# A change to a kernel

A Trainium2 kernel in raw Bass. Each change is traced through the code before it is run; then its result is given, and at the end why.

## The inputs

From the reference program:

~~~python
D_MODEL = 1024
BATCH = 1
SEQ = 256
DEPTH = 2
MEM_LEN = 256
GRID_W = 64
CHUNK = 128
Q_BLOCK = 128
EPS = 1e-6
GM_GROUPS = 4
GM_GROUP_DIM = 128
GM_WIDTH = GM_GROUPS * GM_GROUP_DIM
HEAD_DIM = 64
N_Q_HEADS = 8
N_KV_HEADS = 2
Q_PER_KV = N_Q_HEADS // N_KV_HEADS
ATT_WIDTH = N_Q_HEADS * HEAD_DIM
KV_WIDTH = N_KV_HEADS * HEAD_DIM
ROPE_THETA = 10000.0
MIX_WIDTH = GM_WIDTH + ATT_WIDTH
IN_WIDTH = 2 * GM_WIDTH + ATT_WIDTH + 2 * KV_WIDTH
SPLITS = (GM_WIDTH, 2 * GM_WIDTH, 2 * GM_WIDTH + ATT_WIDTH, 2 * GM_WIDTH + ATT_WIDTH + KV_WIDTH)
X_HEADS = 4
X_HEAD_DIM = D_MODEL // X_HEADS
N_EXPERTS = 16
EC_FACTOR = 2
EXPERT_FF = 1024
RWKV_HEADS = 8
RWKV_HEAD_DIM = 64
RWKV_DIM = RWKV_HEADS * RWKV_HEAD_DIM
DECAY_LORA = 64
ICLR_LORA = 64
GATE_LORA = 128
LNX_EPS = 64e-5
MLA_HEADS = 8
QK_NOPE_DIM = 64
QK_ROPE_DIM = 32
V_HEAD_DIM = 64
Q_LORA_RANK = 256
KV_LORA_RANK = 128
NEG_INF = -1e30
FFN_DIM = 2816
CONV_WIDTH = 3
NORM_EPS = 1e-6
MAX_POS_OFFSET = 1024
def setup_inputs(seed=0):
    out = dict(first_inputs(seed))
    for name, value in second_inputs(seed + 1).items():
        if name != "x":
            out[name + "_2"] = value
    return out
def setup_inputs(seed=0):
    import zlib
    import numpy as np
    out = dict(_drawn_inputs(seed))
    spreads = {}
    factors = {'xattn_norm_g': 4.088,
     'attn_norm_2': 2.767,
     'iclr_base_2': 2.971,
     'lnx_w_2': 6.483,
     'lnx_b_2': 6.608,
     'q_norm_2': 8.0,
     'kv_norm_2': 7.12,
     'conv_b_2': 3.676,
     'final_norm_2': 7.883,
     'ffn_norm_2': 2.969}
    for name, (base, spread) in spreads.items():
        noise = np.random.default_rng([zlib.crc32(name.encode()), seed]).standard_normal(out[name].shape)
        drawn = base * np.exp(spread * noise) if base else spread * noise
        out[name] = jnp.asarray(drawn.astype(out[name].dtype))
    for name, factor in factors.items():
        out[name] = (out[name] * factor).astype(out[name].dtype)
    return out
~~~

## The kernel

This version passes the check below. Parts that the changes do not touch are left out, as marked.

~~~python
import math
import numpy as np
import concourse.bass as bass
from concourse import mybir
from concourse.alu_op_type import AluOpType as ALU
F32 = mybir.dt.float32
F32R = mybir.dt.float32r
I32 = mybir.dt.int32
U32 = mybir.dt.uint32
ACT = mybir.ActivationFunctionType
AX = mybir.AxisListType
P = 128
# ... lines 13 to 34 left out
FFN = 2816
NF = FFN // P
NUP = NF // 2
# ... lines 38 to 57 left out
NDN = -(-NF // 4)
PLAN2, LANDED2, HELD2 = ring_plan(
    [(s, 1) for s in (0, 1, 2, 3)] + [(4, 3)] + [(s, 1) for s in (0, 1, 2, 3, 0, 1, 2, 3)] +
    [((4 + i) % SLOTS, 2) for i in range(NUP)] + [((4 + NUP + i) % SLOTS, 1) for i in range(NDN)])
H_OUT2, HALVES2 = 8, 12
W_IN2, W_LAT, W_GATES, W_ORW, W_OMLA, W_OUT2, W_UP, W_DN = 0, 4, 5, 9, 10, 11, 13, 13 + NUP
CONST_COLS = {}
def _const_layout():
    at = 0
# ... lines 67 to 78 left out
        at, width = CONST_COLS[name]
# ... lines 80 to 110 left out
    cols, at = {}, 0
# ... lines 112 to 115 left out
PAR1, SOON1 = _layout((("mix_g", 8), ("x_g", 8), ("ffn_g", 8), ("branch_g", 8), ("b_s", GM_G), ("router", KD * E)))
PAR2, SOON2 = _layout((("attn_g", 8), ("ffn_g", 8), ("mu", 14), ("decay_base", 4), ("iclr_base", 4), ("k_k", 4),
                       ("k_a", 4), ("r_k", 4), ("lnx_w", 4), ("lnx_b", 4), ("q_g", 2), ("kv_g", 1), ("conv_w", 3 * NF),
                       ("conv_b", NF)))
# ... lines 120 to 155 left out
def group(name, pre=(), first=(), mid=(), second=(), post=()):
    GROUPS[name] = (pre, first, mid, second, post)
group("mem", pre=[("mem_loaded", 16 * NT)])
group("tables", pre=[("tables_loaded", 48)])
group("x", pre=[("x_loaded", 16)])
group("soon", pre=[("soon0_loaded", 16)], first=[("soon1_loaded", 16)], second=[("soon2_loaded", 16)])
group("soon_set", first=[("par1_set", 1)], second=[("par2_set", 1)])
group("late", first=[("late1_loaded", 16)], second=[("late2_loaded", 16)])
group("fin", mid=[("fin1_loaded", 16)], post=[("fin2_loaded", 16)])
group("store", post=[("out_stored", 32)])
group("norm_sq", pre=[("m_sq", 2)], first=[("h1_sq", 2), ("v_sq", 2), ("br_sq", 4), ("h2_sq", 2), ("h3_sq", 2)],
      mid=[("f1_sq", 2)], second=[("n1_sq", 2), ("l_sq", 4), ("n2_sq", 2)], post=[("f2_sq", 2)])
group("norm_rstd", pre=[("m_rstd", 1)],
      first=[("h1_rstd", 1), ("v_rstd", 1), ("qk_rstd", 1), ("br_rstd", 1), ("h2_rstd", 1), ("h3_rstd", 1)],
      mid=[("f1_rstd", 1)], second=[("n1_rstd", 1), ("l_rstd", 1), ("n2_rstd", 1)],
      post=[("f2_rstd", 1)])
group("norm_mean", pre=[("m_mean", 1)],
      first=[("h1_mean", 1), ("v_mean", 1), ("qk_mean", 1), ("br_mean", 1), ("h2_mean", 1), ("h3_mean", 1)],
      mid=[("f1_mean", 1)], second=[("n1_mean", 1), ("l_mean", 1), ("n2_mean", 1)],
      post=[("f2_mean", 1)])
group("norm_xn", pre=[("m_xn", 2)], first=[("h1_xn", 2), ("v_norm", 2), ("br_xn", 4), ("h2_xn", 2), ("h3_xn", 2)],
      second=[("n1_xn", 2), ("l_norm", 4), ("n2_xn", 2)])
group("norm_T", pre=[("m_T", 4)], first=[("h1_T", 4), ("br_T", 4), ("h2_T", 4), ("h3_T", 4)],
      second=[("n1_T", 4), ("l_T", 2), ("n2_T", 4)])
group("norm_cols_a", pre=[("m_cols_a", 4)], first=[("h1_cols_a", KD), ("br_cols_a", KD), ("h2_cols_a", KD), ("h3_cols_a", 4)],
      second=[("n1_cols_a", KD), ("l_cols", 3), ("n2_cols_a", KD)])
group("norm_cols_d", pre=[("m_cols_d", 4)], first=[("h1_cols_d", KD), ("br_cols_d", KD), ("h2_cols_d", KD), ("h3_cols_d", 4)],
      second=[("n1_cols_d", KD), ("n1_whole", 1), ("n2_cols_d", KD)])
group("mix_pe", first=[("uv_full", 4), ("qkv_full", 4), ("mix_full", 2), ("qk_T", 3)])
group("mix_act", first=[("uv_gelu", 4), ("q_cols", 2)])
group("mix_dve", first=[("qkv_rows", 4), ("qk_ss", 1), ("qk_rot", 1), ("k_cols", 1), ("gm_rows", 2 * GM_G)])
group("gqa_pe_scores", first=[("sc_full", 2)], second=[("s2_full", 3)])
group("gqa_pe_turn", first=[("pT_full", 8)], second=[("p2_T", 6)])
group("gqa_pe_out", first=[("at_full", 2)], second=[("o2_full", 2)])
group("gqa_act_exp", first=[("sc_exp", 2 * NQ)], second=[("s2_exp", 2 * MH)])
group("gqa_act_cols", first=[("pT_a", 4)], second=[("p2_cols_a", 3)])
group("gqa_dve_max", first=[("sc_max", 2)], second=[("s2_max", 3)])
group("gqa_dve_cols", first=[("pT_d", 4)], second=[("p2_cols_d", 3)])
group("mla_dve_rows", second=[("p2_rows", 3)])
group("gqa_dve_out", first=[("at_rows", 2)], second=[("o2_cols", 2)])
group("res_pe", first=[("out1_full", 4), ("out2_full", 4)], second=[("out3_full", 4), ("down_full", 4)])
group("res_dve", pre=[("x_start", 2)], first=[("x_mixed", 4), ("x_attended", 4), ("x_routed", 4)],
      mid=[("x_first", 2)], second=[("h_mixed", 4), ("h_ffn", 4)], post=[("y_final", 2)])
group("mem_pe", first=[("xq_full", 4), ("xv0_full", 2), ("xs_full", 2), ("xv1_full", 2), ("xpT_full", 4), ("xo_full", 4)])
group("mem_act", first=[("xq_cols", 4), ("xv0_rows", 2), ("xs_exp", NT * XH), ("xv1_rows", 2), ("xpT_a", 2), ("xo_cols_a", 4)])
group("memk_pe", first=[("xk_full", 4)])
group("memk_act", first=[("xk_cols", 4)])
group("mem_dve", first=[("xs_max", 2), ("xp_rows", 2), ("xpT_d", 2), ("xo_cols_d", 4)])
group("route_pe", first=[("router_full", 2), ("aff_T", 1), ("top_T", 1)])
group("route_act", first=[("router_exp", 2)])
group("route_dve", first=[("router_max", 1), ("aff_rows", 1), ("top_found", 1), ("onehot", 3)])
for n in ("tok_full", "gu_full", "gu_T", "acc_full", "tok_cols", "hid_cols", "pick", "gu_rows", "gate_silu",
          "dn_rows_a", "dn_rows_d"):
    group(n, first=[(n, E)])
group("dn_full", first=[("dn_full", 2 * E)])
group("rope_dve", pre=[("rope_ang", 1)])
group("rope_act", pre=[("rope_set", 2)])
for n, c in (("rw_full", 7), ("kk_full", 2), ("lat_full", 2), ("lora_full", 4), ("kk_root", 2), ("kk_sq", 1), ("kk_unit", 1), ("zeroed", 2), ("lat_rows", 2)):
    group(n, second=[(n, c)])
group("rw_act", second=[("rw_scaled", 14), ("lora_in", 1), ("lora_sig", 8), ("decays", 3)])
group("rw_dve", second=[("mu_set", 1), ("rw_cols", 14), ("log_w", 1), ("log_c", 4), ("c_less", 1)])
for n, c in (("pair_in", 5), ("tok_T", 2), ("tok_d", 2), ("tok_a", 1), ("prod_full", 3), ("prod_masked", 7), ("inv_full", 11),
             ("inv_a", 4), ("inv_d", 7), ("u_full", 1), ("u_rows", 1), ("wu_full", 1), ("wu_rows", 1), ("gh_full", 1),
             ("gh_set", 4), ("q_full", 1), ("q_set", 1), ("state_full", NCH - 2), ("state_set", NCH - 2), ("y_full", 1),
             ("y_cols", 1), ("gates_full", 2), ("gates_sig", 2)):
    group(n, second=[(n, c * PAIRS)])
group("gn_pe", second=[("gn_full", 2), ("bonus_full", 2), ("var_full", 2), ("gateup_full", 2)])
group("gn_act", second=[("gateup_in", 1), ("gn_sq", 2), ("mask_set", 2), ("gn_root", 2)])
group("gn_dve", second=[("y_mid", 2), ("bonus_in", 1), ("bonus_read", 1), ("ya_cols", 2)])
group("mla_pe", second=[("q2_full", 4), ("kv2_full", 4), ("qk2_T", 8), ("br2_full", 8), ("merged_T", 4), ("out3_half", 1), ("up_full", 2 * NUP), ("dn_half", NF // 2 - 1)])
group("half_pe", first=[("half_used", 5)])
group("parts_hi", first=[("w1_hi", HALVES1)], second=[("w2_hi", HALVES2), ("w_hi", 2 * NUP + NF // 2)])
group("parts_lo", first=[("w1_lo", HALVES1)], second=[("w2_lo", HALVES2), ("w_lo", 2 * NUP + NF // 2)])
group("mla_act", second=[("q2_rows", 4), ("kv2_rows", 8), ("qk2_cols_a", 4), ("merged_cols_a", 4)])
group("mla_dve", second=[("qk2_rot", 1), ("qk2_cols_d", 4), ("merged", 4), ("merged_cols_d", 4)])
group("ffn_base", second=[("up_base", 2 * NUP)])
group("ffn_gelu", second=[("up_gelu", NUP)])
group("ffn_conv", second=[("up_conv", NUP)])
group("ffn_act", second=[("up_act", NUP)])
class Signals:
    def __init__(self, nc, ctx):
        self.of = {}
        for name, phases in GROUPS.items():
            sem = ctx.enter_context(nc.semaphore(name))
            base = 0
            for i, phase in enumerate(phases):
                per, at = sum(n for _, n in phase), 0
                for signal, n in phase:
                    assert signal not in self.of, signal
                    self.of[signal] = (sem, base, per, at, n)
                    at += n
                base += per * (L if i in (1, 3) else 1)
    def __call__(self, signal):
        return self.of[signal][0]
    def at(self, signal, l, k=None):
        sem, base, per, at, n = self.of[signal]
        k = n if k is None else k
        return sem, l * per + (base + at) + k
    def prev(self, signal, l):
        sem, base, per, at, n = self.of[signal]
        assert at + n == per and base > 0
        return sem, l * per + base
class Memory:
    def __init__(self, nc):
        self.nc = nc
def allocate(nc, ctx):
    m = Memory(nc)
    def sb(name, *shape, dt=F32):
        return ctx.enter_context(nc.sbuf_tensor(name, [P, *shape], dt))
    ring_at = -(-nc.sbuf_base // 32) * 32
    m.ring = sb("ring", SLOTS, SLAB)
    m.x = sb("x", NT, D)
    m.xn = sb("xn", NT, D)
    hT_at = -(-nc.sbuf_base // 32) * 32
    m.hT = sb("hT", KD, T)
    m.con = sb("con", NCONST)
    m.par = sb("par", NPAR)
    m.soon = sb("soon", SOON)
    m.mem_g = sb("mem_g", KD)
    m.stat = sb("stat", 256)
    m.cs2 = sb("cs2", 2, NT, PE_D // 2)
    area_at = -(-nc.sbuf_base // 32) * 32
    m.area = sb("area", AREA)
    m.top_i = sb("top_i", CAP, dt=U32)
    m.pos_i = sb("pos_i", NT, dt=I32)
    m.ps = ctx.enter_context(nc.psum_tensor("ps", [P, 8, BANK], F32))
    m.landed = [ctx.enter_context(nc.semaphore(f"slab_landed{s}")) for s in range(SLOTS)]
    m.free = [ctx.enter_context(nc.semaphore(f"slab_free{s}")) for s in range(SLOTS)]
    m.s = Signals(nc, ctx)
    m.at, m.prev = m.s.at, m.s.prev
    def const(name):
        at, width = CONST_COLS[name]
        return m.con[:, at:at + width]
    m.const = const
    m.ident = const("ident")
    def par(cols, name):
        at, width = cols[name]
        return m.par[:, at:at + width]
    m.par1 = lambda name: par(PAR1, name)
    m.par2 = lambda name: par(PAR2, name)
# ... lines 296 to 315 left out
    m.merged = view(NT, 2 * GM_W)
# ... lines 317 to 329 left out
    m.R, m.K, m.V = view(PAIRS, T, at=0), view(PAIRS, T), view(PAIRS, T)
# ... lines 331 to 335 left out
    flat = m.xn[:, :, :].rearrange("p t d -> p (t d)")
# ... lines 337 to 344 left out
    m.G, m.S = view(NCH, P), view(NCH - 2, P)
# ... lines 346 to 352 left out
    m.kmT = m.xn[:, :, :].rearrange("p t (h b) -> p (t h) b", b=T)
    m.pm = (view(MH, P, at=after_lat + 2 * PAIRS * T), m.hT[:, :, :])
    m.pmT = m.xn[:, :, :].rearrange("p t (h k b) -> p (t h) k b", k=2, b=P)
# ... lines 356 to 359 left out
    m.cb = view(2, 2, T, at=2 * NF * T)
    def over(name, base, at, *shape):
        return nc.alloc_sbuf_tensor_at(name, [P, *shape], F32R, offset=base + 4 * at)
    m.act_hi, m.act_lo = over("act_hi", area_at, 0, NF, T), over("act_lo", area_at, NF * T, NF, T)
    m.hi = over("slab_hi", area_at, 12288, 2, SLAB // 2)
    m.hT_hi1 = over("hT_hi1", area_at, 10240, KD, T)
    m.hT_hi = over("hT_hi", area_at, 16384, KD, T)
# ... lines 367 to 369 left out
    m.hT_lo = over("hT_lo", hT_at, 0, KD, T)
# ... lines 371 to 380 left out
def act_high_columns(m, act, dst, gain, full, base, done, banks=range(4)):
    for b in banks:
        act.wait_ge(full, base + b + 1)
        for k in (2 * b, 2 * b + 1):
            m.nc.scalar.activation(dst[:, k, :], m.ps[:, b, (k % 2) * T:(k % 2 + 1) * T], ACT.Copy,
                                   scale=gain[:, k:k + 1]).then_inc(done, 1)
def dve_low_columns(m, dve, lo, hi, gain, high_done, base, done, banks=range(4)):
    for b in banks:
        dve.wait_ge(high_done, base + 2 * b + 2)
        for k in (2 * b, 2 * b + 1):
            m.nc.vector.scalar_tensor_tensor(lo[:, k, :], m.ps[:, b, (k % 2) * T:(k % 2 + 1) * T], gain[:, k:k + 1],
                                             hi[:, k, :], ALU.mult, ALU.subtract).then_inc(done, 1)
# ... lines 393 to 401 left out
def pe_columns(m, src, full, banks=range(4)):
    for b in banks:
        for k in range(2):
            for t in range(NT):
                ins = m.nc.tensor.transpose(m.ps[:, b, k * T + t * P:k * T + (t + 1) * P],
                                            src[:, t, (2 * b + k) * P:(2 * b + k + 1) * P], m.ident)
        ins.then_inc(full, 1)
# ... lines 409 to 445 left out
def scalar_start(m, act):
    for t in range(NT):
        act.wait_ge(*m.at("mem_loaded", 0))
        act_squares(m, act, [m.mem_rows[:, t, :]], [m.xn[:, t, :]], [m.stat[:, t:t + 1]], D ** -0.5, m.s("m_sq"))
    act_columns(m, act, m.memT, m.mem_g, *m.at("m_T", 0, 0), m.s("m_cols_a"))
def gpsimd_rstd(m, pool, l, name, squares, c, width, eps):
    at = CONST_COLS["eps"][0] + eps
# ... lines 453 to 461 left out
def vector_start(m, dve):
    dve.wait_ge(*m.at("m_rstd", 0))
    dve_scale_rows(m, m.xn, m.mem_rows, m.stat[:, 64:66], m.s("m_xn"))
# ... lines 465 to 468 left out
def tensor_start(m, pe):
    pe.wait_ge(*m.at("m_xn", 0))
    pe_columns(m, m.xn, m.s("m_T"))
# ... lines 472 to 514 left out
    at = buffer * size if first == W_IN1 else 0
    return first + i, m.hi[:, buffer], m.ring_lo[:, slot, at:at + size], m.ring[:, slot, at:at + size]
def tensor_first(m, pe, l):
    nc, ps, at = m.nc, m.ps, m.at
# ... lines 519 to 528 left out
    def columns_of(src, ready, T_full, a, dcols):
        pe.wait_ge(*at(ready, l))
        pe_columns(m, src, m.s(T_full))
# ... lines 532 to 550 left out
    columns = (m.hT_hi1, m.hT_lo)
# ... lines 552 to 568 left out
    pe_columns(m, m.xn, m.s("h1_T"))
# ... lines 570 to 642 left out
    pe_columns(m, m.xn, m.s("br_T"))
# ... lines 644 to 647 left out
    pe_columns(m, m.xn, m.s("h2_T"), range(3))
    pe.wait_ge(*at("xk_cols", l))
    pe_columns(m, m.xn, m.s("h2_T"), (3,))
# ... lines 651 to 702 left out
def tensor_experts(m, pe, l, release, free_released, columns_of):
    nc, ps, at = m.nc, m.ps, m.at
    mm = nc.tensor.matmul
    columns_of(m.xn, "h3_xn", "h3_T", "h3_cols_a", "h3_cols_d")
# ... lines 707 to 729 left out
    with pe.Fori(0, E) as e:
# ... lines 731 to 733 left out
        for k in range(KD):
            for t in range(NT):
                ins = mm(ps[:, 0, k * CAP:(k + 1) * CAP], m.xn[:, t, k * P:(k + 1) * P], m.onehot[:, t, bass.ds(e * CAP, CAP)],
# ... lines 737 to 771 left out
def norm_squares(m, act, x_ready, done):
    sem, count = x_ready
    for t in range(NT):
        act.wait_ge(sem, count - (NT - 1 - t))
        act_squares(m, act, [m.x[:, t, :]], [m.xn[:, t, :]], [m.stat[:, t:t + 1]], D ** -0.5, done)
# ... lines 777 to 781 left out
def scalar_first(m, act, l):
    nc, ps, at, s = m.nc, m.ps, m.at, m.s
# ... lines 784 to 798 left out
    act_high_columns(m, act, m.hT_hi1, m.par1("mix_g"), *at("h1_T", l, 0), s("h1_cols_a"))
# ... lines 800 to 806 left out
    act_squares(m, act, [m.vg[:, t, :] for t in range(NT)], [m.xn[:, t, 0:GM_W] for t in range(NT)],
# ... lines 808 to 828 left out
    for t in range(NT):
        act.wait_ge(*at("at_rows", l, t + 1))
        for br in range(2):
            part = slice(br * GM_W, (br + 1) * GM_W)
            go(m.xn[:, t, part], m.merged[:, t, part], ACT.Square, scale=GM_W ** -0.5,
# ... lines 834 to 836 left out
    act_high_columns(m, act, m.hT_hi1, m.par1("branch_g"), *at("br_T", l, 0), s("br_cols_a"), (0, 1))
    split(H_OUT + 1, "br_xn")
    act_high_columns(m, act, m.hT_hi1, m.par1("branch_g"), *at("br_T", l, 0), s("br_cols_a"), (2, 3))
# ... lines 840 to 845 left out
    act_high_columns(m, act, m.hT_hi1, m.par1("x_g"), *at("h2_T", l, 0), s("h2_cols_a"))
# ... lines 847 to 873 left out
    act_columns(m, act, m.hT, m.par1("ffn_g"), *at("h3_T", l, 0), s("h3_cols_a"))
# ... lines 875 to 887 left out
    at, s = m.at, m.s
# ... lines 889 to 906 left out
def vector_norm(m, dve, l, name, gain):
    dve.wait_ge(*m.at(name + "_rstd", l))
    dve_scale_rows(m, m.xn, m.x, m.stat[:, 64:66], m.s(name + "_xn"))
    dve_columns(m, dve, m.hT, gain, *m.at(name + "_T", l, 0), m.s(name + "_cols_d"))
def vector_parts(m, dve, l):
# ... lines 912 to 914 left out
    def high_norm(name, gain, q, by_half):
        dve.wait_ge(*m.at(name + "_rstd", l))
        dve_scale_rows(m, m.xn, m.x, m.stat[:, 64:66], m.s(name + "_xn"))
        split(q)
        for half in range(2):
            if half and by_half:
                split(q + 1)
            dve_low_columns(m, dve, m.hT_lo, m.hT_hi1, gain, *m.at(name + "_cols_a", l, 0), m.s(name + "_cols_d"),
# ... lines 923 to 935 left out
def vector_mix(m, dve, l):
    v, ps, at, s = m.nc.vector, m.ps, m.at, m.s
# ... lines 938 to 988 left out
    for t in range(NT):
        dve.wait_ge(*at("mix_full", l, t + 1))
        for g in range(GM_G):
            part = slice(g * P, (g + 1) * P)
            v.scalar_tensor_tensor(m.merged[:, t, part], ps[:, 4 + t, part], m.par1("b_s")[:, g:g + 1], m.ug[:, t, part],
# ... lines 994 to 1000 left out
    for t in range(NT):
# ... lines 1002 to 1012 left out
        v.tensor_tensor(m.merged[:, t, GM_W:].rearrange("p (h d) -> p h d", d=HD),
                        ps[:, 4 * t, :].rearrange("p (h d) -> p h d", d=HD), bc(inv, HD), ALU.mult).then_inc(s("at_rows"), 1)
    dve.wait_ge(*at("br_rstd", l))
    for t in range(NT):
        for br in range(2):
            part = slice(br * GM_W, (br + 1) * GM_W)
            c = 70 + 2 * t + br
            v.tensor_scalar(m.xn[:, t, part], m.merged[:, t, part], m.stat[:, c:c + 1], None, ALU.mult).then_inc(s("br_xn"), 1)
    for half in range(2):
        split(H_OUT + half)
        dve_low_columns(m, dve, m.hT_lo, m.hT_hi1, m.par1("branch_g"), *at("br_cols_a", l, 0), s("br_cols_d"), (2 * half, 2 * half + 1))
# ... lines 1024 to 1026 left out
def vector_memory(m, dve, l):
    v, ps, at, s = m.nc.vector, m.ps, m.at, m.s
# ... lines 1029 to 1047 left out
    for b in range(4):
        dve.wait_ge(*at("xo_cols_a", l, b + 1))
        two_k = slice(2 * b, 2 * b + 2)
        v.tensor_tensor(m.hT_lo[:, two_k, :], two(ps[:, b, :]), m.hT_hi1[:, two_k, :], ALU.subtract).then_inc(s("xo_cols_d"), 1)
# ... lines 1052 to 1054 left out
def vector_route(m, dve, l):
    v, ps, at, s = m.nc.vector, m.ps, m.at, m.s
    vector_norm(m, dve, l, "h3", m.par1("ffn_g"))
# ... lines 1058 to 1090 left out
def vector_experts(m, dve, l):
    v, ps, at, s = m.nc.vector, m.ps, m.at, m.s
    up = ps[:, 0, :].rearrange("p (c n) -> p c n", n=P)[:, :, 2 * CAP:]
    with dve.Fori(0, E) as e:
        n = e + l * E + 1
        dve.wait_ge(s("tok_full"), n)
        v.tensor_tensor(m.tokT, ps[:, 0, 0:KD * CAP].rearrange("p (k c) -> p k c", c=CAP), bc(m.par1("ffn_g"), CAP), ALU.mult)\
# ... lines 1098 to 1120 left out
def sync_second(m, sp, l):
# ... lines 1122 to 1147 left out
    for j in range(NUP):
        i = W_UP + j
        free(i)
        if j == 1:
            sp.wait_ge(*m.at("merged", l))
# ... lines 1153 to 1155 left out
    for j in range(NDN):
        whole(W_DN + j, "w_ffn_down_2", 0, k=min(4, NF - 4 * j), n=D, k0=4 * j)
# ... lines 1158 to 1168 left out
def tensor_second(m, pe, l):
    nc, ps, at, s = m.nc, m.ps, m.at, m.s
# ... lines 1171 to 1188 left out
    def norm_columns(name):
        pe.wait_ge(*at(name + "_xn", l))
        pe_columns(m, m.xn, s(name + "_T"))
# ... lines 1192 to 1202 left out
                first, ins = exact(m, half_bank(m, (4, 5, 6, 7, 0, 1, 2)[q], c), [a[:, k, c * P:(c + 1) * P] for a in w],
                                   [a[:, k, :] for a in columns], k == 0, k == KD - 1)
                free_released(first)
        ins.then_inc(s("rw_full"), 1)
        if q % 2:
            release.append(W_IN2 + q // 2)
        if q == 5:
            pe.wait_ge(*at("kk_sq", l))
            for b in range(2):
                mm(ps[:, 6 + b, :], m.const("head_sum"), m.sq[:, 2 * b:2 * b + 2, :], start=True, stop=True)\
                    .then_inc(s("kk_full"), 1)
    keys = lat_slab(m)[0]
    landed(W_LAT)
    pe.wait_ge(*at("rw_cols", l, 2))
    w = parts(H_OUT2 - 1)
    pe.wait_ge(*at("n1_whole", l))
    for t in range(NT):
        tokens = slice(t * P, (t + 1) * P)
        for k in range(KD):
            first, ins = exact(m, ps[:, 3 + t, 0:QL], [a[:, k, tokens] for a in columns], [a[:, k, :] for a in w],
                               k == 0, k == KD - 1)
            free_released(first)
        if t == NT - 1:
            release.append(W_IN2 + 3)
        for k in range(KD):
            ins = mm(ps[:, 3 + t, QL:LAT], m.hT[:, k, tokens], keys[:, k, :], start=k == 0, stop=k == KD - 1)
            if k == 0:
                free_released(ins)
        ins.then_inc(s("lat_full"), 1)
        if t == 0:
            pe.wait_ge(*at("late2_loaded", l))
            pe.wait_ge(*at("kk_root", l))
            pe.wait_ge(*at("lora_in", l))
            pe.wait_ge(*at("rw_cols", l, 13))
            up = m.par2("lora_up")
            for b in range(4):
                rows = slice(64 * (b // 2), 64 * (b // 2) + 64)
                for i in range(2):
                    tile = 2 * (b % 2) + i
                    ins = mm(half_bank(m, (5, 6, 7, 0)[b], i), up[rows, tile * P:(tile + 1) * P], m.wa[rows, :],
                             start=True, stop=True)
                ins.then_inc(s("lora_full"), 1)
    landed(W_GATES)
    pe.wait_ge(*at("lora_sig", l, 4))
    for step in gate_steps(m, 0, 0):
        step()
    with pe.Fori(0, PAIRS - 1) as p:
        tensor_pair(m, pe, l, p, landed)
    tensor_pair(m, pe, l, PAIRS - 1, landed, last=True)
    release += [W_GATES + j for j in range(4)]
    tensor_mla(m, pe, l, used, free_released)
    pe.wait_ge(*at("o2_cols", l))
    for j, src in ((1, m.o2T), (0, m.yaT)):
        if j == 0:
            pe.wait_ge(*at("ya_cols", l))
        w = weights((W_ORW, W_OMLA)[j], 4, D)
        for i in range(4):
            nh, t = i // 2, i % 2
            for k in range(4):
                ins = mm(ps[:, 4 * j + i, :], src[:, k, t * P:(t + 1) * P], w[:, k, nh * BANK:(nh + 1) * BANK],
                         start=k == 0, stop=k == 3)
                if k == 0:
# ... lines 1265 to 1276 stand in the diff
            for k in range(KD // 2):
                first, ins = exact(m, ps[:, 4 + 2 * nh + t, :], [a[:, kh * KD // 2 + k, t * P:(t + 1) * P] for a in columns],
                                   [a[:, k, :] for a in w], kh == 0 and k == 0, kh == 1 and k == KD // 2 - 1)
                free_released(first)
            if kh == 1:
                ins.then_inc(s("out3_full"), 1)
        if j == 0:
            ins.then_inc(s("out3_half"), 1)
        elif kh == 1:
            release.append(W_OUT2 + nh)
    norm_columns("n2")
    for j in range(NUP):
        if j >= 4:
            pe.wait_ge(*at("up_act", l, j - 3))
        for g in range(2):
            q = 2 * j + g
            pe.wait_ge(*at("w_lo", l, q + 1))
            w = [a.rearrange("p (k n) -> p k n", k=KD) for a in ffn_half(m, q)[:2]]
            for c in range(2):
                for k in range(KD):
                    first, ins = exact(m, half_bank(m, (2 * j + g) % 8, c), [a[:, k, c * P:(c + 1) * P] for a in w],
                                       [a[:, k, :] for a in columns], k == 0, k == KD - 1)
                    free_released(first)
            ins.then_inc(s("up_full"), 1)
        release.append(W_UP + j)
    pe.wait_ge(*at("up_act", l))
    for r in range(NF // 2):
        q = 2 * NUP + r
        pe.wait_ge(*at("w_lo", l, q + 1))
        w = [a.rearrange("p (k n) -> p k n", k=2) for a in ffn_half(m, q)[:2]]
        for b in range(4):
            nh, t = b // 2, b % 2
            for i in range(2):
                k = 2 * r + i
                first, ins = exact(m, ps[:, 4 + b, :], [a[:, k, t * P:(t + 1) * P] for a in (m.act_hi, m.act_lo)],
                                   [a[:, i, nh * BANK:(nh + 1) * BANK] for a in w], k == 0, k == NF - 1)
                free_released(first)
            if r == NF // 2 - 1:
                ins.then_inc(s("down_full"), 1)
        if r < NF // 2 - 1:
            ins.then_inc(s("dn_half"), 1)
            if r % 2:
                release.append(W_DN + r // 2)
    mm(ps[:, 0, 0:32], m.ident, m.ident[:, 0:32], start=True, stop=True).then_inc(used(W_DN + NDN - 1), 1)
def half2(m, q):
    if q >= H_OUT2:
        slot, half = PLAN2[W_OUT2 + (q - H_OUT2) // 2].slot, slice(q % 2 * (SLAB // 2), (q % 2 + 1) * (SLAB // 2))
        return m.hi[:, q % 2], m.ring_lo[:, slot, half], m.ring[:, slot, half]
    slot, half = PLAN2[W_IN2 + q // 2].slot, slice(q % 2 * T, (q % 2 + 1) * T)
    cut = lambda a: a[:, slot, :].rearrange("p (k n) -> p k n", k=KD)[:, :, half]
    return m.hi[:, q % 2].rearrange("p (k n) -> p k n", k=KD), cut(m.ring_lo), cut(m.ring)
def ffn_half(m, q):
    i = W_UP + q // 2
    half = slice(q % 2 * (SLAB // 2), (q % 2 + 1) * (SLAB // 2))
    slot = PLAN2[i].slot
    return m.hi[:, q % 2, :], m.ring_lo[:, slot, half], m.ring[:, slot, half]
def half_bank(m, b, i):
    return m.ps[:, b, i * T:(i + 1) * T]
def gate_steps(m, j, t):
    def step(k):
        ins = m.nc.tensor.matmul(m.ps[:, 6 + t, :], m.hT[:, k, t * P:(t + 1) * P],
                                 m.ring[:, bass.ds(j, 1), k * BANK:(k + 1) * BANK].rearrange("p o n -> p (o n)"),
# ... lines 1339 to 1343 left out
    nc, ps, s = m.nc, m.ps, m.s
# ... lines 1345 to 1457 left out
def tensor_mla(m, pe, l, used, free_released):
    nc, ps, at, s = m.nc, m.ps, m.at, m.s
# ... lines 1460 to 1476 left out
    for i in range(8):
# ... lines 1478 to 1482 left out
        if i < 4:
# ... lines 1484 to 1486 left out
            ins.then_inc(s("q2_full"), 1)
        else:
            c0 = (i % 2) * BANK
            mm(out, m.latT[:, 2, t * P:(t + 1) * P], kv_up[:, 0, c0:c0 + BANK], start=True, stop=True).then_inc(s("kv2_full"), 1)
# ... lines 1491 to 1496 left out
    for b in range(8):
# ... lines 1498 to 1510 left out
        ins.then_inc(s("qk2_T"), 1)
# ... lines 1512 to 1543 left out
    up = m.par2("gate_up")
# ... lines 1545 to 1563 left out
def scalar_second(m, act, l):
    nc, ps, at, s = m.nc, m.ps, m.at, m.s
# ... lines 1566 to 1580 left out
    act_high_columns(m, act, m.n1_hi, m.par2("attn_g"), *at("n1_T", l, 0), s("n1_cols_a"))
# ... lines 1582 to 1597 left out
    for b in range(4):
        act.wait_ge(*at("lora_full", l, b + 1))
        for i in range(2):
            tile = 2 * (b % 2) + i
            go((m.LW, m.A)[b // 2][:, tile, :], half_bank(m, (5, 6, 7, 0)[b], i), ACT.Sigmoid,
               bias=m.par2(("decay_base", "iclr_base")[b // 2])[:, tile:tile + 1]).then_inc(s("lora_sig"), 1)
    for t in range(NT):
        act.wait_ge(*at("lat_full", l, t + 1))
        go(m.lat[:, t, :], ps[:, 3 + t, 0:LAT], ACT.Copy).then_inc(s("lat_rows"), 1)
    zero = m.const("scan")[:, 0:1].unsqueeze(2).to_broadcast([P, NCH, P])
    go(m.G, zero, ACT.Copy).then_inc(s("zeroed"), 1)
    act.wait_ge(*at("kk_unit", l))
    go(m.H, zero, ACT.Copy).then_inc(s("zeroed"), 1)
    act.wait_ge(*at("c_less", l))
    go(m.LW, m.LW, ACT.Exp).then_inc(s("decays"), 1)
    go(m.E1, m.C, ACT.Exp).then_inc(s("decays"), 1)
    act.wait_ge(*at("decays", l, 2))
    go(m.C, m.C, ACT.Exp, scale=-1.0).then_inc(s("decays"), 1)
    act.wait_ge(*at("lat_rows", l))
    junk = m.S.rearrange("p n b -> p (n b)")
    for t in range(NT):
        for i, part in enumerate((slice(0, QL), slice(QL, QL + KVL))):
            n = part.stop - part.start
            go(junk[:, t * (QL + KVL) + part.start:t * (QL + KVL) + part.stop], m.lat[:, t, part], ACT.Square,
               scale=n ** -0.5, accum_out=col(10 + 2 * t + i)).then_inc(s("l_sq"), 1)
    gate_rows(m, act, l, 0, 0)
    with act.Fori(0, PAIRS - 1) as p:
        scalar_pair(m, act, l, p)
    scalar_pair(m, act, l, PAIRS - 1, last=True)
    for c in range(3):
        if c != 1:
            act.wait_ge(*at("l_T", l, c // 2 + 1))
        gain = m.par2("q_g")[:, c:c + 1] if c < 2 else m.par2("kv_g")
        go(m.latT[:, c, :], half_bank(m, 2 + c // 2, c % 2), ACT.Copy, scale=gain).then_inc(s("l_cols"), 1)
    for i in range(4):
        t, c0, c1 = i // 2, (0, BANK)[i % 2], (BANK, MH * QKD)[i % 2]
        act.wait_ge(*at("q2_full", l, i + 1))
        go(m.qm[:, t].rearrange("p h d -> p (h d)")[:, c0:c1], ps[:, 2 + i % 2, 0:c1 - c0], ACT.Copy).then_inc(s("q2_rows"), 1)
    for b in range(2):
        act.wait_ge(*at("y_mid", l, b + 1))
        go(m.LW[:, 2 * b:2 * b + 2, :], m.y[:, 2 * b:2 * b + 2, :], ACT.Square, scale=HD ** -0.5).then_inc(s("gn_sq"), 1)
    act.wait_ge(*at("bonus_in", l))
    for dst, src in ((m.ident_r, m.ident), (m.causal_r, m.const("causal"))):
        go(dst[:, :], src, ACT.Copy).then_inc(s("mask_set"), 1)
    for i in range(4):
        act.wait_ge(*at("kv2_full", l, i + 1))
        heads = ps[:, 2 + i % 2, :].rearrange("p (h d) -> p h d", d=2 * NOPE)
        half = slice(4 * (i % 2), 4 * (i % 2) + 4)
        go(m.km[:, i // 2, half, 0:NOPE], heads[:, :, 0:NOPE], ACT.Copy).then_inc(s("kv2_rows"), 1)
        go(m.vm[:, i // 2, (i % 2) * 256:(i % 2 + 1) * 256].rearrange("p (h d) -> p h d", d=NOPE), heads[:, :, NOPE:], ACT.Copy)\
            .then_inc(s("kv2_rows"), 1)
    for b in range(4):
        act.wait_ge(*at("qk2_T", l, b + 1))
        go(m.qmT[0:QKD, 2 * b:2 * b + 2, :], two(ps[0:QKD, MLA_BANKS[b], :]), ACT.Copy).then_inc(s("qk2_cols_a"), 1)
    for b in range(2):
        act.wait_ge(*at("var_full", l, b + 1))
        go(m.C[:, 2 * b:2 * b + 2, :], two(ps[:, b, :]), ACT.Sqrt, bias=m.const("lnx_eps")).then_inc(s("gn_root"), 1)
    for i, (t, h0, h1) in enumerate(mla_parts()):
        act.wait_ge(*at("s2_max", l, i + 1))
        for h in range(h0, h1):
            go(m.pm[t][:, h, 0:(t + 1) * P], mla_scores(m, t)[:, h, :], ACT.Exp, bias=col(S_MAX + MH * t + h), scale=QKD ** -0.5,
               accum_out=col(S_SUM + MH * t + h)).then_inc(s("s2_exp"), 1)
    for t in range(NT):
        if t:
            act.wait_ge(*at("o2_full", l, 1))
        for j in range(t + 1):
            act.wait_ge(*at("p2_T", l, (1, 3 + j)[t]))
            mla_prob_columns(m, go, t, j, ACT.Copy).then_inc(s("p2_cols_a"), 1)
    split_out(0, "o2_full")
    split_out(1, "o2_full")
    for b in range(4):
        act.wait_ge(*at("merged_T", l, b + 1))
        go(m.hT_hi[:, 2 * b:2 * b + 2, :], two(ps[:, b, :]), ACT.Copy).then_inc(s("merged_cols_a"), 1)
# ... lines 1671 to 1677 stand in the diff
            landed2(m, act, l, W_UP + q // 2)
            if r >= 2:
                act.wait_ge(*at("dn_half", l, r - 1))
            elif q >= 2:
                act.wait_ge(*at("up_full", l, q - 1))
# ... lines 1683 to 1688 stand in the diff
        if j >= 2:
            act.wait_ge(*at("up_act", l, j - 1))
        for c in range(2):
            f = 2 * j + c
            go(m.cb[:, j % 2, c, :], half_bank(m, 2 * j % 8, c), ACT.Identity, bias=m.par2("conv_b")[:, f:f + 1],
               scale=m.par2("conv_w")[:, 2 * NF + f:2 * NF + f + 1]).then_inc(s("up_base"), 1)
        act.wait_ge(*at("up_conv", l, j + 1))
        go(m.cb[:, j % 2], m.cb[:, j % 2], ACT.Gelu).then_inc(s("up_gelu"), 1)
        split(2 * j + 3)
    for q in range(2 * NUP + 2, 2 * NUP + NF // 2):
        split(q)
def mla_prob_columns(m, op, t, j, *args):
    n = (4, 2)[t]
    src = m.ps[:, (2, 4)[t] + j, :].rearrange("p (h k b) -> p h k b", h=n, b=P)
    return op(m.pmT[:, n * j:n * j + n, 0:t + 1, :], src, *args)
def gate_rows(m, act, l, j, t):
    act.wait_ge(*pair_counter(m, l, j)("gates_full", t + 1))
    m.nc.scalar.activation(m.sg[:, t, bass.ds(j * BANK, BANK)], m.ps[:, 6 + t, :], ACT.Sigmoid).then_inc(m.s("gates_sig"), 1)
def scalar_pair(m, act, l, p, last=False):
    ps, s, M = m.ps, m.s, m.mat
    count = pair_counter(m, l, p)
    def copy(wait, dst, src, done):
        act.wait_ge(*count(*wait))
        return m.nc.scalar.activation(dst, src, ACT.Copy).then_inc(s(done), 1)
    def units(b):
        return ps[:, b, :].rearrange("p (h t b) -> p h t b", h=2, t=NT)
    copy(("tok_T", 2), m.kvtok, ps[:, 1, :].rearrange("p (a t b) -> p a t b", a=2, t=NT), "tok_a")
    copy(("inv_full", 1), M["D2"], units(0), "inv_a")
    copy(("inv_full", 3), M["D"], units(0), "inv_a")
    copy(("u_full", 1), m.rb[:, :, :, HD:], ps[:, 4, 0:4 * HD].rearrange("p (h t b) -> p h t b", h=2, t=NT), "u_rows")
    copy(("inv_full", 9), M["DT"], units(2), "inv_a")
    copy(("inv_full", 10), M["D2"], units(3), "inv_a")
    act.wait_ge(*count("wu_full", 1))
    for h in range(2):
        ins = m.nc.scalar.activation(m.WU[:, :, :, h, :], units(5)[:, h].rearrange("p t (w b) -> p t w b", w=2), ACT.Copy)
    ins.then_inc(s("wu_rows"), 1)
    gate_rows(m, act, l, p, 1)
    if not last:
        gate_rows(m, act, l, p + 1, 0)
def gpsimd_second(m, pool, l):
    at, s = m.at, m.s
    pool.wait_ge(*m.prev("h_ffn", l))
    pool.dma_start(m.par[:, SOON:SOON + NLATE2], m.d["late2"][bass.ds(l, 1)].rearrange("l p n -> p (l n)"))\
        .then_inc(s("late2_loaded"), 16)
    gpsimd_rstd(m, pool, l, "n1", "n1_sq", 0, NT, 0)
    gpsimd_rstd(m, pool, l, "l", "l_sq", 10, 2 * NT, 0)
    gpsimd_rstd(m, pool, l, "n2", "n2_sq", 0, NT, 0)
    pool.dma_start(m.soon[:, :], m.d["soon"][bass.ds(l + (L + 1), 1)].rearrange("l p n -> p (l n)")).then_inc(s("soon2_loaded"), 16)
def vector_rope(m, dve):
    v = m.nc.vector
    cos, sin, turns, pos = (m.rope_tmp[:, i] for i in range(4))
    dve.wait_ge(*m.at("tables_loaded", 0))
    v.tensor_copy(pos[:, 0:NT], m.pos_i[:, :])
    dve.drain()
    for t in range(NT):
        v.tensor_scalar(sin[:, t * PE_D // 2:(t + 1) * PE_D // 2], m.const("freq"), pos[:, t:t + 1], None, ALU.mult)
    dve.drain()
    magic = 1.5 * 2.0 ** 23
    v.tensor_scalar(turns, sin, 1.0 / (2 * math.pi), None, ALU.mult)
    for step in (magic, -magic):
        dve.drain()
        v.tensor_scalar(turns, turns, step, None, ALU.add)
    c1 = 6.28125
# ... lines 1752 to 1766 left out
def vector_second(m, dve, l):
    v, ps, at, s = m.nc.vector, m.ps, m.at, m.s
    stt = v.scalar_tensor_tensor
    vector_set_par(m, dve, l, "soon2_loaded", "par2_set")
    v.tensor_scalar(m.stat[:, S_MU:S_MU + SHIFT_TILES], m.par2("mu"), -1.0, 1.0, ALU.mult, ALU.add).then_inc(s("mu_set"), 1)
# ... lines 1772 to 1774 left out
    dve.wait_ge(*at("n1_rstd", l))
    dve_scale_rows(m, m.xn, m.x, m.stat[:, 64:66], s("n1_xn"))
    split_in(0)
    dve_low_columns(m, dve, m.n1_lo, m.n1_hi, m.par2("attn_g"), *at("n1_cols_a", l, 0), s("n1_cols_d"))
    split_in(1)
    for i in range(SHIFT_TILES):
        if i % 2 == 0 and i // 2 + 2 < H_OUT2:
            split_in(i // 2 + 2)
        dve.wait_ge(*at("rw_scaled", l, i // 2 * 2 + 2))
        dst = shift_tile(m, i)
        stt(dst[:, 1:], half_bank(m, (4, 5, 6, 7, 0, 1, 2)[i // 2], i % 2)[:, 0:T - 1], m.par2("mu")[:, i:i + 1], dst[:, 1:],
            ALU.mult, ALU.add).then_inc(s("rw_cols"), 1)
        if i == 5:
            dve.wait_ge(*at("n1_cols_d", l))
            v.tensor_tensor(m.hT[:, :, :], m.n1_hi[:, :, :], m.n1_lo[:, :, :], ALU.add).then_inc(s("n1_whole"), 1)
        if i == 7:
            dve.wait_ge(*at("rw_cols", l, 8))
            v.tensor_tensor(m.KK, m.K, tiles_bc(m.par2("k_k")), ALU.mult)
            dve.drain()
            v.tensor_tensor(m.sq, m.KK, m.KK, ALU.mult).then_inc(s("kk_sq"), 1)
    dve.wait_ge(*at("kk_root", l))
    v.reciprocal(m.rs, m.rs)
    dve.drain()
    v.tensor_tensor(m.KK, m.KK, m.rs, ALU.mult).then_inc(s("kk_unit"), 1)
    dve.wait_ge(*at("lora_sig", l, 4))
    v.tensor_scalar(m.LW, m.LW, -math.exp(-0.5), None, ALU.mult).then_inc(s("log_w"), 1)
    dve.wait_ge(*at("log_w", l))
    for i in range(PAIRS):
        v.tensor_tensor_scan(m.C[:, i, :], m.const("scan"), m.LW[:, i, :], 0.0, ALU.mult, ALU.add).then_inc(s("log_c"), 1)
    dve.wait_ge(*at("log_c", l))
    v.tensor_tensor(m.LW, m.C, m.LW, ALU.subtract).then_inc(s("c_less"), 1)
    dve.wait_ge(*at("lora_sig", l))
    dve.wait_ge(*at("kk_unit", l))
    stt(m.sq, m.A, 1.0, tiles_bc(m.par2("k_a")), ALU.subtract, ALU.mult)
    dve.drain()
    stt(m.K, m.sq, 1.0, m.K, ALU.add, ALU.mult)
    v.tensor_tensor(m.A, m.KK, m.A, ALU.mult)
    dve.drain()
    dve.wait_ge(*at("decays", l))
    dve.wait_ge(*at("zeroed", l))
    dve.wait_ge(*at("lat_rows", l))
    v.memset(m.stat[:, 254:255], 0.0)
    with dve.Fori(0, PAIRS) as p:
        vector_pair(m, dve, l, p)
    vector_mla(m, dve, l)
    vector_rwkv_out(m, dve, l)
    split_in(H_OUT2)
    split_in(H_OUT2 + 1)
    dve.wait_ge(*at("gates_sig", l))
    for i in range(4):
        nh, t = i // 2, i % 2
        dve.wait_ge(*at("br2_full", l, 4 + i + 1))
        for j in range(2):
            v.tensor_tensor(m.m1[:, j, :], m.sg[:, t, j * D + nh * BANK:j * D + (nh + 1) * BANK], ps[:, 4 * j + i, :], ALU.mult)
        dve.drain()
        v.tensor_tensor(m.xn[:, t, nh * BANK:(nh + 1) * BANK], m.m1[:, 0, :], m.m1[:, 1, :], ALU.add).then_inc(s("merged"), 1)
        dve.drain()
    for b in range(4):
        dve.wait_ge(*at("merged_cols_a", l, b + 1))
        two_k = slice(2 * b, 2 * b + 2)
        v.tensor_tensor(m.hT_lo[:, two_k, :], two(ps[:, b, :]), m.hT_hi[:, two_k, :], ALU.subtract).then_inc(s("merged_cols_d"), 1)
    for half in range(2):
        split_in(H_OUT2 + 2 + half)
# ... lines 1838 to 1849 stand in the diff
        dve.wait_ge(*at("up_base", l, 2 * j + 2))
        for back in (1, 2):
            for c in range(2):
                f = (2 - back) * NF + 2 * j + c
                dst = m.cb[:, j % 2, c, back:]
                ins = stt(dst, half_bank(m, 2 * j % 8, c)[:, 0:T - back], m.par2("conv_w")[:, f:f + 1], dst, ALU.mult, ALU.add)
            if back == 1:
                dve.drain()
        ins.then_inc(s("up_conv"), 1)
        dve.wait_ge(*at("up_gelu", l, j + 1))
        dve.wait_ge(*at("up_full", l, 2 * j + 2))
        gated = m.cb[:, j % 2]
        v.tensor_tensor(gated, gated, two(ps[:, (2 * j + 1) % 8, :]), ALU.mult)
        split(2 * j + 3)
        dve.drain()
        v.tensor_copy(m.act_hi[:, 2 * j:2 * j + 2, :], gated)
        dve.drain()
        v.tensor_tensor(m.act_lo[:, 2 * j:2 * j + 2, :], gated, m.act_hi[:, 2 * j:2 * j + 2, :], ALU.subtract)\
            .then_inc(s("up_act"), 1)
    for q in range(2 * NUP + 2, 2 * NUP + NF // 2):
        split(q)
    add_into_x(m, dve, *at("down_full", l, 0), s("h_ffn"))
def vector_pair(m, dve, l, p):
    v, ps, s, M = m.nc.vector, m.ps, m.s, m.mat
    tt = v.tensor_tensor
    count = pair_counter(m, l, p)
    def wait(signal, k):
        dve.wait_ge(*count(signal, k))
    def mine(a):
        return a[:, bass.ds(p, 1), :].rearrange("p o (t b) -> p (o t) b", b=P)
    def units(b):
        return ps[:, b, :].rearrange("p (h t b) -> p h t b", h=2, t=NT)
    def masked(name, b, part, mask):
        src = ps[:, b:b + 2, 0:NT * P].rearrange("p h (t b) -> p h t b", t=NT) if part is None else \
            ps[:, b:b + 2, :].rearrange("p h (t w b) -> p h t w b", t=NT, w=2)[:, :, :, part, :]
        for h in range(2):
            ins = tt(M[name][:, h], src[:, h], m.const(mask).unsqueeze(1).to_broadcast([P, NT, P]), ALU.mult)
        ins.then_inc(s("prod_masked"), 1)
    v.scalar_tensor_tensor(m.arp[:, :, 0, :], mine(m.KK), -1.0, mine(m.LW), ALU.mult, ALU.mult).then_inc(s("pair_in"), 1)
    tt(m.btp, mine(m.A), mine(m.C), ALU.mult).then_inc(s("pair_in"), 1)
    tt(m.ktp, mine(m.K), mine(m.C), ALU.mult).then_inc(s("pair_in"), 1)
    v.tensor_copy(m.vtp, mine(m.V)).then_inc(s("pair_in"), 1)
    tt(m.arp[:, :, 1, :], mine(m.R), mine(m.E1), ALU.mult).then_inc(s("pair_in"), 1)
    wait("tok_T", 1)
    v.tensor_copy(m.rb.rearrange("p h t b -> p t h b")[:, :, :, 0:HD], ps[:, 0, 0:T].rearrange("p (t h b) -> p t h b", t=NT, h=2))\
        .then_inc(s("tok_d"), 1)
    v.tensor_copy(m.btok, ps[:, 0, T:].rearrange("p (t b) -> p t b", t=NT)).then_inc(s("tok_d"), 1)
    wait("prod_full", 1)
    masked("DT", 2, 0, "up16")
    wait("prod_full", 3)
    masked("D", 0, None, "low16")
    wait("prod_masked", 2)
    tt(M["ID"].rearrange("p h t b -> p (h t) b"), M["D"].rearrange("p h t b -> p (h t) b"),
       m.ident.unsqueeze(1).to_broadcast([P, 2 * NT, P]), ALU.add).then_inc(s("prod_masked"), 1)
    masked("X", 0, None, "low32x")
    wait("inv_full", 2)
    v.tensor_copy(M["D2T"], units(1)).then_inc(s("inv_d"), 1)
    masked("Arb", 2, 1, "up32d")
    wait("inv_full", 4)
    v.tensor_copy(M["DT"], units(1)).then_inc(s("inv_d"), 1)
    masked("Aak", 4, 0, "up32")
    masked("Ark", 4, 1, "up32d")
    wait("inv_full", 5)
# ... lines 1913 to 1945 left out
def vector_rwkv_out(m, dve, l):
    v, ps, at, s = m.nc.vector, m.ps, m.at, m.s
# ... lines 1948 to 1952 left out
    for i in range(PAIRS):
        v.tensor_scalar(m.y[:, i, :], m.y[:, i, :], m.par2("lnx_w")[:, i:i + 1], m.par2("lnx_b")[:, i:i + 1], ALU.mult, ALU.add)
# ... lines 1955 to 1963 left out
def vector_mla(m, dve, l):
    v, ps, at, s = m.nc.vector, m.ps, m.at, m.s
# ... lines 1966 to 1977 left out
    tt(m.A, m.A, tiles_bc(m.par2("r_k")), ALU.mult).then_inc(s("bonus_in"), 1)
# ... lines 1979 to 1996 left out
    for b in range(4):
        dve.wait_ge(*at("qk2_T", l, 4 + b + 1))
# ... lines 1999 to 2036 left out
def vector_end(m, dve):
    dve.wait_ge(*m.at("fin2_loaded", 0))
    dve.wait_ge(*m.at("f2_rstd", 0))
    for t in range(NT):
        m.nc.vector.scalar_tensor_tensor(m.xn[:, t, :], m.x[:, t, :], m.stat[:, 64 + t:65 + t], m.fin2, ALU.mult, ALU.mult)\
            .then_inc(m.s("y_final"), 1)
def sync_end(m, sp, out):
    for t in range(NT):
        sp.wait_ge(*m.at("y_final", 0, t + 1))
        sp.dma_start(out[0, t * P:(t + 1) * P, :], m.xn[:, t, :]).then_inc(m.s("out_stored"), 16)
# ... lines 2047 to 2112 left out
~~~

## The check

Each version is built for the chip and then run in the instruction-level simulator with its race detector on. The run must end, and the outputs must be finite and agree with the reference within bounds. A version can fail by a data race, a semaphore race, a deadlock, NaN or inf, wrong values, a read of memory that it has not written, or a refusal by the build. The simulator fills memory that was never written with NaN and refuses most reads of bytes that still belong to an earlier tile. The race detector takes semaphore waits and drains, with what follows from them, as order. Queue order serves between TensorE's matmuls and transposes, except in the row-tile case below; on another engine it does not order a compute instruction's write after an earlier compute instruction's read, whatever the distance. It also counts as data races, when nothing orders them, two engines on one PSUM bank and 32-partition quadrant, reads included; two matmuls from different row tiles of one tiling mode into one bank and quadrant; and two Pool instructions in which different Q7 cores both read or both write the same 16 partitions, the cores being counted from each operand's start partition. A wait on an engine's compute instruction covers its earlier compute instructions. Most reads of SBUF or PSUM bytes last written under another tensor's name are refused, padding included.

## Change 1, to the kernel above

~~~diff
--- before.py
+++ after.py
@@ -1265,12 +1265,12 @@
                     free_released(ins)
             ins.then_inc(s("br2_full"), 1)
         release.append((W_ORW, W_OMLA)[j])
-    pe.wait_ge(*at("merged", l))
-    pe_columns(m, m.xn, s("merged_T"))
     columns = (m.hT_hi, m.hT_lo)
     for j in range(4):
         nh, kh = j // 2, j % 2
         if j < 2:
+            pe.wait_ge(*at("merged", l, 2 * (j + 1)))
+            pe_columns(m, m.xn, s("merged_T"), (2 * j, 2 * j + 1))
             pe.wait_ge(*at("merged_cols_d", l, 2 * (j + 1)))
         w = [a.rearrange("p (k n) -> p k n", n=BANK) for a in parts(H_OUT2 + j)]
         for t in range(NT):
@@ -1671,7 +1671,6 @@
     split_out(2, "out3_half")
     split_out(3, "out3_full", 2)
     norm_squares(m, act, at("h_mixed", l), s("n2_sq"))
-    act_high_columns(m, act, m.hT_hi, m.par2("ffn_g"), *at("n2_T", l, 0), s("n2_cols_a"))
     def split(q):
         if q < 2 * NUP + NF // 2:
             r = q - 2 * NUP
@@ -1683,6 +1682,7 @@
             high(m, *ffn_half(m, q)).then_inc(s("w_hi"), 1)
     split(0)
     split(1)
+    act_high_columns(m, act, m.hT_hi, m.par2("ffn_g"), *at("n2_T", l, 0), s("n2_cols_a"))
     for j in range(NUP):
         split(2 * j + 2)
         act.wait_ge(*at("up_full", l, 2 * j + 1))
@@ -1838,12 +1838,12 @@
         add_into_x(m, dve, *at("out3_full", l, 0), s("h_mixed"), (half,))
     dve.wait_ge(*at("n2_rstd", l))
     dve_scale_rows(m, m.xn, m.x, m.stat[:, 64:66], s("n2_xn"))
-    dve_low_columns(m, dve, m.hT_lo, m.hT_hi, m.par2("ffn_g"), *at("n2_cols_a", l, 0), s("n2_cols_d"))
     def split(q):
         if q < 2 * NUP + NF // 2:
             dve.wait_ge(*at("w_hi", l, q + 1))
             low(m, *ffn_half(m, q)).then_inc(s("w_lo"), 1)
     split(0)
+    dve_low_columns(m, dve, m.hT_lo, m.hT_hi, m.par2("ffn_g"), *at("n2_cols_a", l, 0), s("n2_cols_d"))
     split(1)
     for j in range(NUP):
         split(2 * j + 2)
~~~

### Trace

1. The hunks, in order.
 - `tensor_second`: the single `pe.wait_ge(*at("merged", l))` and the four-bank `pe_columns(... "merged_T")` become two pieces inside `for j in range(4)`. At j=0 there is a wait for merged 2 and transposes into banks 0 and 1. At j=1 there is a wait for merged 4 and transposes into banks 2 and 3.
 - `scalar_second`: the n2 `act_high_columns` (banks 0 to 3 into `hT_hi`) moves after `split(0)` and `split(1)`, which write `m.hi`.
 - `vector_second`: the n2 `dve_low_columns` (into `hT_lo`) moves after `split(0)`.

2. Is merged 2 enough data for banks 0 and 1? DVE runs `nh, t = i // 2, i % 2`. So i=0 and i=1 write `xn` columns 0 to 511 for both t. `pe_columns` for b=0,1 reads columns (2b+k)*128, which are 0 to 511. DVE's own PSUM reads at i=0,1 are banks 0, 4, 1 and 5. The j=0 transposes write banks 0 and 1, and the j=0,1 matmuls write `4 + 2 * nh + t`, banks 4 and 5. Those reads precede the merged increments, and a wait on a compute instruction covers the earlier compute instructions on its engine. This half is ordered.

3. Does splitting the transposes break the open accumulation in banks 4 and 5? It runs from kh=0 to kh=1, with transposes into banks 2 and 3 in between. The Trainium skill says that the written-bits are cleared only in the 2 KiB bank that the output hits, so banks 4 and 5 keep theirs.

4. Do the semaphore values still match? `merged_T` and `out3_half` share one semaphore: `group("mla_pe", second=[("q2_full", 4), ("kv2_full", 4), ("qk2_T", 8), ("br2_full", 8), ("merged_T", 4), ("out3_half", 1), ...])`. `Signals.at` gives `l * per + (base + at) + k`, so a signal's number means something only if increments come in the listed order. Let B be the value after br2_full (offset 24 in the phase). Then merged_T k waits for B+k, and out3_half waits for B+5.

5. Increments of that semaphore before the change are four transposes, B+1 to B+4, then `if j == 0: ins.then_inc(s("out3_half"), 1)`, B+5. After the change, by hand:
 - j=0 transposes, bank 0: B+1; bank 1: B+2.
 - j=0 matmuls end with the out3_half increment: B+3.
 - j=1 transposes, bank 2: B+4; bank 3: B+5.

6. The waits are unchanged. ACT runs `act.wait_ge(*at("merged_T", l, b + 1))`, then reads `ps[:, b, :]` into `hT_hi`. For b=0 and 1 the values B+1 and B+2 are right. For b=2 it waits for B+3, which the out3_half increment meets. The bank 2 transposes come later on PE, after `at("merged", l, 4)`. For b=3 it waits for B+4, met when bank 2 is done and bank 3 is not.

7. Does another wait hold ACT back? The printed loop over b has only the merged_T wait. PE's j=1 block waits for merged 4, not for ACT, before it transposes. So nothing orders ACT's read of bank 2 with PE's write of bank 2, nor the bank 3 pair. ACT's read of bank 2 is also not ordered with DVE's i=2 read of bank 2 (`ps[:, 4 * j + i, :]`). The skill counts any two engines on one bank and quadrant as a collision, reads included.

8. Would this be a hang or a semaphore race instead? All the increments come from PE in a fixed order, so B+3 is always the same increment. The totals agree by j=1, B+5, so later waits are met. PE's wait for merged_cols_d 4 is met, by columns made from wrong contents. No hang follows.

9. Remaining places: hunks 2 and 3. `split(0)` now writes `m.hi[:, 0]` without the n2_T wait before it. `norm_squares` waits for all of h_mixed, which follows `out3_full`, hence the last out3 matmuls that read `m.hi`. The write is ordered. `w_hi` and `n2_cols_a` sit on separate semaphores. ACT does split 0, split 1, then the columns; DVE does split 0, the columns, then split 1, so neither waits on something behind itself. Slab W_UP is in slot 4 by the plan, last used by W_LAT, far earlier; the lines that release it are left out. No fault seen there.

10. Weighing: the shared counter is the fault, present on every schedule. In each trip ACT's reads of banks 2 and 3 are unordered with PE's transposes into them. Wrong values would follow too, but the race detector should report first. The forecast is a data race on PSUM banks 2 and 3.

Verdict before the run: it fails with a data race (chance of passing: 3 in 100).

### Result

The version failed with a data race.

~~~text
PsumBankConflict: PSUM bank conflict (core 0): Activation READ(ps) and the earlier PE WRITE(ps) both use PSUM bank 2, partitions 0-31, and nothing orders them: the earlier instruction is PE instruction #5320 and engine Activation is only synchronized with PE instructions through #5316.
Prior Instruction I-6050 :  PE Matmult out=[dt.float32@ps_set+1408:[[4096, 128], [1, 128]]] in=[dt.float32@con_set:[[1893, 128], [1, 128]], dt.float32@xn_set+1664:[[2048, 128], [1, 128]]] start_tensor_calc=True stop_tensor_calc=True is_transpose=True tile_size=(128, 128) tile_position=(0, 0)  update:S[mla_pe]++1
Current Instruction I-1500 : ACT Activation wait:S[mla_pe]>=R[Activation_tmp_1497] out=[dt.float32r@hT_hi_53_set+1024:[[2048, 128], [1, 512]]] in=[dt.float32@ps_set+1024:[[4096, 128], [1, 512]], 0, 1, 0] func=ActivationFunctionType.Copy  update:S[mla_act]++1
~~~

## Trying a fix

Steps 4 to 7 found this. ACT I-1500 is the bank 2 read: its `mla_pe` wait ends at PE #5316, the `out3_half` increment, while the transpose into `ps_set+1408` is PE #5320. `out3_half` must leave the counter of `merged_T`.

~~~diff
--- before.py
+++ after.py
@@ -194,5 +194,5 @@
 group("mla_dve_rows", second=[("p2_rows", 3)])
 group("gqa_dve_out", first=[("at_rows", 2)], second=[("o2_cols", 2)])
-group("res_pe", first=[("out1_full", 4), ("out2_full", 4)], second=[("out3_full", 4), ("down_full", 4)])
+group("res_pe", first=[("out1_full", 4), ("out2_full", 4)], second=[("out3_half", 1), ("out3_full", 4), ("down_full", 4)])
 group("res_dve", pre=[("x_start", 2)], first=[("x_mixed", 4), ("x_attended", 4), ("x_routed", 4)],
       mid=[("x_first", 2)], second=[("h_mixed", 4), ("h_ffn", 4)], post=[("y_final", 2)])
@@ -223,5 +223,5 @@
 group("gn_act", second=[("gateup_in", 1), ("gn_sq", 2), ("mask_set", 2), ("gn_root", 2)])
 group("gn_dve", second=[("y_mid", 2), ("bonus_in", 1), ("bonus_read", 1), ("ya_cols", 2)])
-group("mla_pe", second=[("q2_full", 4), ("kv2_full", 4), ("qk2_T", 8), ("br2_full", 8), ("merged_T", 4), ("out3_half", 1), ("up_full", 2 * NUP), ("dn_half", NF // 2 - 1)])
+group("mla_pe", second=[("q2_full", 4), ("kv2_full", 4), ("qk2_T", 8), ("br2_full", 8), ("merged_T", 4), ("up_full", 2 * NUP), ("dn_half", NF // 2 - 1)])
 group("half_pe", first=[("half_used", 5)])
 group("parts_hi", first=[("w1_hi", HALVES1)], second=[("w2_hi", HALVES2), ("w_hi", 2 * NUP + NF // 2)])
~~~

`merged_T` 3 and 4 now name the bank 2 and 3 transposes. In `res_pe`, `out3_half` comes at j=0, before `out3_full` at j=1 and j=3, so the listed order is PE's order, and `at` shifts every base. No semaphore is added. The risks are a left-out line that counts either group by hand, and the moved n2 columns, which the stopped run may not have reached. Both look small. Chance of passing: 89 in 100.

The patched version passed the check.

The pass confirms that recounting `merged_T` without `out3_half` ends the reported fault; the patched version was not run on a chip. It cures it: all of change 1 stays, and no wait or increment is added. The forecast's "`at` shifts every base" is false: `Signals.__init__` sets the bases, and in both edited groups every base stays as it was; what changes is `per` of the second phase and the offsets of signals within it. The two n2 moves passed only together with the rest.

## Why change 1 failed

The rule is in the code: `Signals.at` turns a signal and its index into one fixed count, so the increments must come in the order of the `group` list.

The passing kernel had the same ACT wait; there the transposes into all four banks preceded `out3_half`.

A chip would be harmed: ACT can copy bank 2 before its transposes, and the PSUM page measures PE writes against ScalarE reads in one bank and quadrant as errors with wrong data. Not run on a chip.

The trace in hindsight. Steps 5 and 6 decided it.

Step 7 is false in "ACT's read of bank 2 is also not ordered with DVE's i=2 read of bank 2". PE's `out3_half` comes after its wait for `merged_cols_d` 2, and DVE reaches that increment after all four merged iterations, so B+3 does order those reads before ACT's. The PE pair is the fault.

Step 9 met the left-out lines that release W_LAT; its pass on hunks 2 and 3 is supported by the patched version, which keeps both moves. Bank 3, one count early too, is not named by the message; in the patched version ACT's wait for B+4 is met by the bank 3 transposes.

To carry over. When increments that share a counting semaphore are moved past one another, recount every wait on that semaphore against the new issue order, including waits in lines the change leaves alone.
